# A change to a kernel

A Trainium2 kernel in raw Bass for eight cores. Each change is traced through the code before it is run; then its result is given, and at the end why.

## The inputs

From the reference program:

~~~python
D_MODEL = 1024
BATCH = 8
SEQ = 2048
DEPTH = 2
DEC_BATCH = 32
DEC_SEQ = 4
PAST_LEN = 16384
N_A_LAYERS = DEPTH // 2
N_B_LAYERS = DEPTH - N_A_LAYERS
GLA_HEADS = 4
GLA_QK = D_MODEL // 2
GLA_V = D_MODEL
GLA_DK = GLA_QK // GLA_HEADS
GLA_DV = GLA_V // GLA_HEADS
GLA_RANK = 16
GLA_TAU = 16.0
GLA_CHUNK = 64
GLA_IN = 2 * GLA_QK + GLA_V + GLA_RANK + GLA_V
GLA_NORM_EPS = 1e-6
DIL_HEADS = 16
DIL_HD = D_MODEL // DIL_HEADS
DIL_WINDOWS = (128, 512, 2048)
DIL_DILATIONS = (1, 4, 16)
N_GROUPS = len(DIL_WINDOWS)
MAX_WINDOW = max(DIL_WINDOWS)
DIL_SCALE = DIL_HD ** -0.5
ROPE_THETA = 10000.0
D_FF = 2816
FFN_RES = 0.5
ALPHA = (2 * DEPTH) ** 0.25
BETA = (8 * DEPTH) ** -0.25
LN_EPS = 1e-5
N_MOD = 9
def setup_inputs(seed: int = 0) -> dict:
    key = jax.random.key(seed)
    ks = iter(jax.random.split(key, 32))
    def nrm(shape, s):
        return jax.random.normal(next(ks), shape, jnp.float32) * s
    wb = min(MAX_WINDOW, PAST_LEN)
    return {
        'x_prompt': nrm((BATCH, SEQ, D_MODEL), 1.0),
        'x_sample': nrm((DEC_BATCH, DEC_SEQ, D_MODEL), 1.0),
        'state_gla': nrm((N_A_LAYERS, DEC_BATCH, GLA_HEADS, GLA_DK, GLA_DV), 1.0),
        'cache_k': nrm((DEC_BATCH, wb, DIL_HEADS, DIL_HD), 1.0),
        'cache_v': nrm((DEC_BATCH, wb, DIL_HEADS, DIL_HD), 1.0),
        'c_prompt': nrm((BATCH, D_MODEL), 1.0),
        'c_sample': nrm((DEC_BATCH, D_MODEL), 1.0),
        'w_ada': nrm((DEPTH, D_MODEL, N_MOD * D_MODEL), 0.01),
        'b_ada': nrm((DEPTH, N_MOD * D_MODEL), 0.01),
        'ln_g': 1.0 + nrm((DEPTH, 3, D_MODEL), 0.02),
        'ln_b': nrm((DEPTH, 3, D_MODEL), 0.02),
        'w_ffn1_up': nrm((DEPTH, D_MODEL, 2 * D_FF), D_MODEL ** -0.5),
        'w_ffn1_down': nrm((DEPTH, D_FF, D_MODEL), D_FF ** -0.5 * BETA),
        'w_ffn2_up': nrm((DEPTH, D_MODEL, 2 * D_FF), D_MODEL ** -0.5),
        'w_ffn2_down': nrm((DEPTH, D_FF, D_MODEL), D_FF ** -0.5 * BETA),
        'w_in_a': nrm((N_A_LAYERS, D_MODEL, GLA_IN), D_MODEL ** -0.5),
        'w_gate2_a': nrm((N_A_LAYERS, GLA_RANK, GLA_QK), GLA_RANK ** -0.5),
        'b_gate_a': nrm((N_A_LAYERS, GLA_QK), 0.1),
        'g_onorm_a': 1.0 + nrm((N_A_LAYERS, GLA_DV), 0.02),
        'w_out_a': nrm((N_A_LAYERS, GLA_V, D_MODEL), GLA_V ** -0.5 * BETA),
        'w_ada_kv': nrm((D_MODEL, 2 * D_MODEL), 0.01),
        'b_ada_kv': nrm((2 * D_MODEL,), 0.01),
        'w_kv': nrm((D_MODEL, 2 * DIL_HEADS * DIL_HD), D_MODEL ** -0.5),
        'w_q_b': nrm((N_B_LAYERS, D_MODEL, N_GROUPS * DIL_HEADS * DIL_HD), D_MODEL ** -0.5),
        'w_out_b': nrm((N_B_LAYERS, DIL_HEADS * DIL_HD, D_MODEL), (DIL_HEADS * DIL_HD) ** -0.5 * BETA),
    }
~~~

## The kernel

This version passes the check below. Parts that the changes do not touch are left out, as marked.

~~~python
import numpy as np
from contextlib import ExitStack
import concourse.bass as bass
import concourse.mybir as mybir
from concourse.bass_utils import run_bass_kernel_spmd
F32 = mybir.dt.float32
BF16 = mybir.dt.bfloat16
I8 = mybir.dt.int8
AF = mybir.ActivationFunctionType
ALU = mybir.AluOpType
AX = mybir.AxisListType
D = 1024
KC = 8
T = 2048
NSMP = 16
NT = T + NSMP
DFF = 2816
NJ = 22
ALPHA = (2 * 2) ** 0.25
LN_EPS = 1e-5
EPSP = LN_EPS / (ALPHA * ALPHA)
GLA_IN = 3088
BIG = 3.38e38
DKS = 128 ** -0.5
HALVES = [[(0, 512), (512, 512)], [(1024, 512), (1536, 512), (2048, 16)]]
TILES = [(0, 512), (512, 512), (1024, 512), (1536, 512), (2048, 16)]
VT_TILES = [(i * 128, 128) for i in range(16)] + [(2048, 16)]
LOS = [lo for lo, n in TILES]
FFN_LI = (0, 2, 3, 5)
GLA_LI = 1
ATT_LI = 4
def mk(ap, dims):
    return bass.AP(ap.tensor, ap.offset, [list(d) for d in dims])
def split_last(ap, a, b):
    d = list(ap.ap)
    st, c = d[-1]
    assert c == a * b
    return mk(ap, d[:-1] + [(st * b, a), (st, b)])
def bcast_last(ap, n):
    return mk(ap, list(ap.ap) + [(0, n)])
def cols(ap, c0, dims):
    v = ap[:, c0:c0 + 1]
    return mk(v, [v.ap[0]] + list(dims))
def by_token(ap, n):
    return mk(ap, list(ap.ap)[:-1] + [(1, 32), (32, 4), (128, 4)]) if n == 512 else ap
def tok_order(ap, n):
    return mk(ap, list(ap.ap)[:-1] + [(16, 32), (4, 4), (1, 4)]) if n == 512 else ap
UP = {}
RES = {}
LNT = {}
for f_ in range(4):
    for hi_, tiles_ in enumerate(HALVES):
        for j_ in range(NJ):
            for lo_, n_ in tiles_:
                UP[f_, hi_, j_, lo_] = len(UP)
for li_ in range(6):
    if li_ in FFN_LI:
        for tiles_ in HALVES:
            for c_ in range(KC):
                for lo_, n_ in tiles_:
                    RES[li_, lo_, c_] = len(RES)
    else:
        for lo_ in LOS:
            for c_ in range(KC):
                RES[li_, lo_, c_] = len(RES)
    for lo_ in LOS:
        LNT[li_, lo_] = len(LNT)
def xn_no(li, lo, c):
    return LNT[li, lo] * KC + c
QU = [(c_, g_, lo_, n_) for tiles_ in HALVES for c_ in range(KC) for g_ in range(3) for lo_, n_ in tiles_]
QN = {(c_, g_, lo_): i_ for i_, (c_, g_, lo_, n_) in enumerate(QU)}
NQ0 = KC * 3 * 2
NSTEP = KC * 4 * 2
NSET = 3 * NSTEP
NSU = 32
MOD = {}
for li_ in (0, 1, 2, "kv", 3):
    for lo_ in LOS[:4]:
        for k_ in range(KC):
            MOD[li_, lo_, k_] = len(MOD)
for k_ in range(KC):
    for lo_ in LOS[:2]:
        MOD["q", lo_, k_] = len(MOD)
for key_, los_ in (("q", LOS[2:4]), (5, LOS[2:4])):
    for lo_ in los_:
        for k_ in range(KC):
            MOD[key_, lo_, k_] = len(MOD)
SMOD = {key_: i_ for i_, key_ in enumerate((0, 1, 2, "kv", 3, "q", 5))}
def build_program():
    nc = bass.Bass("TRN2", target_bir_lowering=False)
    es = ExitStack()
    def din(name, shape, dt=F32):
        return nc.dram_tensor(name, list(shape), dt, kind="ExternalInput").ap()
    def dout(name, shape, dt=F32):
        return nc.dram_tensor(name, list(shape), dt, kind="ExternalOutput").ap()
# ... lines 96 to 126 left out
    kscr = nc.dram_tensor("kscr", [KC, 128, T], BF16, kind="Internal").ap()
    vscr = nc.dram_tensor("vscr", [NT, 1536], BF16, kind="Internal").ap()
    qscr = nc.dram_tensor("qscr", [KC, 4, 128, 1536], BF16, kind="Internal").ap()
    st_s = dout("st_s", [4, 128, 4, 256])
    def sb(name, shape, dt):
        return es.enter_context(nc.sbuf_tensor(name, list(shape), dt))[:]
    def ps(name, shape, dt):
        return es.enter_context(nc.psum_tensor(name, list(shape), dt))[:]
    def sem(name):
        return es.enter_context(nc.semaphore(name))
    def at(name, off, shape, dt):
        if off == 0:
            with nc.sbuf_tensor(name, list(shape), dt) as t:
                return t[:]
        with nc.sbuf_tensor("gap_" + name, [128, off], I8):
            with nc.sbuf_tensor(name, list(shape), dt) as t:
                return t[:]
# ... lines 144 to 153 left out
    qbd = sb("qbd", [128, KC, 4, 24], BF16)
    qs_t = mk(cin_sb, [cin_sb.ap[0], (16, 2), (1, 16)])
    psF = ps("psF", [128, 8, 512], F32)
    psB = psF[:, 7, :].bitcast(BF16)
# ... lines 158 to 167 left out
    d_wup = [sem("d_wup0"), sem("d_wup1"), sem("d_wup2")]
# ... lines 169 to 185 left out
    d_qz = [sem("d_qz0"), sem("d_qz1")]
    d_kt = [sem("d_kt0"), sem("d_kt1")]
    d_msk = sem("d_msk")
    d_ck = [sem("d_ck0"), sem("d_ck1")]
# ... lines 190 to 245 left out
    a_sq = sem("a_sq")
    v_ss = sem("v_ss")
    a_rs4 = sem("a_rs4")
    v_rs4 = sem("v_rs4")
    v_on = sem("v_on")
    p_ont = sem("p_ont")
    v_sr = sem("v_sr")
    v_vst1 = sem("v_vst1")
    p_kp = sem("p_kp")
    a_xb = sem("a_xb")
    p_sw = sem("p_sw")
    v_kt1 = sem("v_kt1")
    v_kt2 = sem("v_kt2")
    v_ko = sem("v_ko")
    a_kb = sem("a_kb")
    p_vp = sem("p_vp")
    a_vo = sem("a_vo")
    v_vb = sem("v_vb")
    p_qp = sem("p_qp")
    a_qxb = sem("a_qxb")
    p_qsw = sem("p_qsw")
    v_qt1 = sem("v_qt1")
    v_qt2 = sem("v_qt2")
    g_qo = sem("g_qo")
    v_qs = sem("v_qs")
    g_init = sem("g_init")
    p_s = sem("p_s")
    a_p = sem("a_p")
    v_mk = sem("v_mk")
    p_vv = sem("p_vv")
    a_nl = sem("a_nl")
    v_nm = sem("v_nm")
    p_ckt = sem("p_ckt")
    v_ckt = sem("v_ckt")
    p_cs = sem("p_cs")
    a_cp = sem("a_cp")
    v_cm = sem("v_cm")
    v_cg = sem("v_cg")
    p_co = sem("p_co")
    v_crd = sem("v_crd")
    v_co = sem("v_co")
    wada_buf = [at("wada%d" % i, i * 18432, [128, KC, 1152], BF16) for i in range(2)]
    f_h0 = at("f_h0", 0, [128, KC, 1024], BF16)
    f_h1 = at("f_h1", 0, [128, KC, 1040], BF16)
    f_g = at("f_g", 16640, [128, NJ, 1040], BF16)
    f_wdn = [at("f_wdn%d" % i, 62400 + i * 5632, [128, NJ, 128], BF16) for i in range(2)]
    f_wup = [at("f_wup%d" % i, 73664 + i * 4096, [128, 2, KC, 128], BF16) for i in range(3)]
    f_z = [at("f_z%d" % i, 85952 + i * 1024, [128, 512], BF16) for i in range(6)]
    f_sa = [at("f_sa%d" % i, 92096 + i * 2048, [128, 512], F32) for i in range(2)]
    f_mu, f_va, f_rs = {}, {}, {}
    for i, pair in enumerate(((0, 1024), (512, 1536))):
        for j, (nm, dct) in enumerate((("f_mu", f_mu), ("f_va", f_va), ("f_rs", f_rs))):
            dct[pair[0]] = dct[pair[1]] = at(nm + str(i), 96192 + (i * 3 + j) * 2048, [128, 512], F32)
# ... lines 299 to 333 left out
    k_vst = [at("k_vst%d" % i, 67840 + i * 3072, [128, KC, 192], BF16) for i in range(2)]
    k_wada = [at("k_wada%d" % i, 73984 + i * 6144, [128, KC, 384], BF16) for i in range(2)]
    k_xb = [at("k_xb%d" % i, 86272 + i * 1024, [128, 512], BF16) for i in range(2)]
    k_cos = at("k_cos", 88320, [128, NT], F32)
    k_sin = at("k_sin", 96576, [128, NT], F32)
    k_t1 = at("k_t1", 104832, [128, 512], F32)
    k_t2 = at("k_t2", 106880, [128, 512], F32)
    k_out = [at("k_out%d" % i, 108928 + i * 2048, [128, 512], F32) for i in range(2)]
    k_vout = at("k_vout", 113024, [128, 1024], F32)
    k_tmp16 = at("k_tmp16", 117120, [128, KC, 16], F32)
    q_h0 = f_h0
    q_h1 = at("q_h1", 16640, [128, KC, 1040], BF16)
    q_w = [at("q_w%d" % i, 113280 + i * 6144 if i < 2 else 33280 + (i - 2) * 6144, [128, KC, 384], BF16) for i in range(KC)]
    q_xb = [at("q_xb%d" % i, 70144 + i * 1024, [128, 512], BF16) for i in range(2)]
    q_t1 = [at("q_t1%d" % i, 72192 + i * 2048, [128, 512], F32) for i in range(2)]
    q_t2 = [at("q_t2%d" % i, 76288 + i * 2048, [128, 512], F32) for i in range(2)]
    q_st = [at("q_st%d" % i, 80384 + i * 1024, [128, 512], BF16) for i in range(4)]
    q_cs1 = at("q_cs1", 84480, [128, 2, 1040], F32)
    q_cs0 = at("q_cs0", 125568, [128, 2, 1024], F32)
    oT = {0: at("oT0", 0, [128, KC, 512], BF16), 512: at("oT1", 8192, [128, KC, 512], BF16),
          T: at("oTs", 16384, [128, KC, 16], BF16),
          1024: at("oT2", 16640, [128, KC, 512], BF16), 1536: at("oT3", 24832, [128, KC, 512], BF16)}
    t_msk = at("t_msk", 33280, [128, 1408], BF16)
    t_kt = [at("t_kt0", 133760, [128, T], BF16), at("t_kt1", 36096, [128, T], BF16)]
    t_v = [at("t_v0", 92800, [128, 3, 16, 192], BF16), at("t_v1", 40192, [128, 3, 16, 192], BF16)]
    t_nf = at("t_nf", 62208, [128, 512], F32)
    t_qz = [[at("t_qz0%d" % i, 125568 + i * 3072, [128, 3, 512], BF16) for i in range(2)],
            [at("t_qz1%d" % i, 66304 + i * 3072, [128, 3, 512], BF16) for i in range(2)]]
    t_P = [at("t_P%d" % i, 84480 + i * 2048, [128, 1024], BF16) for i in range(4)]
    c_kt = [at("c_kt%d" % i, 58624 + i * 1792, [128, 896], BF16) for i in range(2)]
    c_P = [at("c_P%d" % i, 81856 + i * 768, [128, 192], F32) for i in range(2)]
    c_pg = [at("c_pg%d" % i, 83392 + i * 128, [128, 8, 8], BF16) for i in range(2)]
    c_rd = at("c_rd", 83648, [128, 8], F32)
    c_k = [at("c_k%d" % i, 111232 + i * 7168, [128, 7, 256], BF16) for i in range(2)]
    c_v = [at("c_v%d" % i, 111232 + i * 7168 + 3584, [128, 7, 256], BF16) for i in range(2)]
    c_vn = at("c_vn", 131712, [16, KC, 128], BF16)
    o_w = at("o_w", 92800, [128, KC, 1024], BF16)
    o_mu = [at("o_mu%d" % i, 111232 + i * 6144, [128, 512], F32) for i in range(2)]
    o_va = [at("o_va%d" % i, 113280 + i * 6144, [128, 512], F32) for i in range(2)]
    o_rs = [at("o_rs%d" % i, 115328 + i * 6144, [128, 512], F32) for i in range(2)]
    o_t = [at("o_t%d" % i, 123520 + i * 2048, [128, 512], F32) for i in range(2)]
    o_tmp16 = at("o_tmp16", 127616, [128, KC, 16], F32)
    ADA1_END = 24
    wada1_w = [k_wada[i % 2] for i in range(ADA1_END)]
    def bank(b, n, p=128):
        return psF[0:p, b, 0:n]
    def ln_bufs(li, lo, n):
        if li in FFN_LI:
            return f_mu[lo][:, 0:n], f_va[lo][:, 0:n], f_rs[lo][:, 0:n], f_t
        if li == GLA_LI:
            return g_tf[3][:, 0:n], g_tf[4][:, 0:n], g_tf[5][:, 0:n], (g_tf[6], g_tf[7])
        p = (lo // 512) % 2
        return o_mu[p][:, 0:n], o_va[p][:, 0:n], o_rs[p][:, 0:n], o_t
    def z_bufs(li, i, lo, n):
        zb = g_z if li == GLA_LI else f_z
        zb, zq = zb[(i % 3) * 2], zb[(i % 3) * 2 + 1]
        return zb[:, 0:n], (zq[:, 0:n] if lo < T else zb[:, n:2 * n]), (None if lo < T else zb[:, 0:2 * n])
    def stat_banks(li, lo, n):
        if lo >= T:
            return psF[:, 6, 0:n], psF[:, 6, n:2 * n]
        p = (lo // 512) % 2 if li != GLA_LI else 0
        return psF[:, 2 * p, 0:n], psF[:, 2 * p + 1, 0:n]
    def y_bank(li, i, n):
        return psF[:, (2 if li == GLA_LI else 4) + i % 2, 0:n]
    def pe_stat(e, li, lo, n, c):
        i = RES[li, lo, c]
        zb, zq, both = z_bufs(li, i, lo, n)
        mu, e2 = stat_banks(li, lo, n)
        e.wait_ge(a_z, i + 1)
        if lo >= T:
            e.matmul(psF[:, 6, 0:2 * n], lhsT=ones_b, rhs=both, start=(c == 0), stop=(c == KC - 1)).then_inc(p_stat, 1)
            return
        e.matmul(mu, lhsT=ones_b, rhs=zb, start=(c == 0), stop=(c == KC - 1))
        e.matmul(e2, lhsT=ones_b, rhs=zq, start=(c == 0), stop=(c == KC - 1)).then_inc(p_stat, 1)
    def dve_res(e, li, lo, n, c, mod_t, g_oc):
        i = RES[li, lo, c]
        Y = y_bank(li, i, n)
# ... lines 411 to 421 left out
    def act_z(e, li, lo, n, c):
        i = RES[li, lo, c]
        zb, zq, _ = z_bufs(li, i, lo, n)
        xs = x[:, c, lo:lo + n]
        e.wait_ge(v_res, i + 1)
        if i >= 3:
            e.wait_ge(p_stat, i - 2)
        e.activation(out=zb, in_=xs, func=AF.Identity)
        e.activation(out=zq, in_=xs, func=AF.Square).then_inc(a_z, 1)
    def act_ln_stats(e, li, lo, n):
        L = LNT[li, lo]
        mu, va, rs, _ = ln_bufs(li, lo, n)
        mu_ps, e2_ps = stat_banks(li, lo, n)
        e.wait_ge(p_stat, RES[li, lo, KC - 1] + 1)
        e.activation(out=mu, in_=mu_ps, func=AF.Identity)
        e.activation(out=va, in_=mu_ps, func=AF.Square).then_inc(a_mu, 1)
        e.wait_ge(v_var, L + 1)
        e.activation(out=rs, in_=va, func=AF.Ln, bias=EPSP, scale=1.0).then_inc(a_sd, 1)
        e.wait_ge(a_sd, L + 1)
        e.activation(out=rs, in_=rs, func=AF.Exp, scale=-0.5).then_inc(a_rs, 1)
    def dve_ln_stats(e, li, lo, n):
        L = LNT[li, lo]
        mu, va, rs, _ = ln_bufs(li, lo, n)
        mu_ps, e2_ps = stat_banks(li, lo, n)
        e.wait_ge(a_mu, L + 1)
        e.tensor_tensor(out=va, in0=e2_ps, in1=va, op=ALU.subtract).then_inc(v_var, 1)
    def dve_ln_x(e, li, lo, n, c):
        i = xn_no(li, lo, c)
        mu, va, rs, tb = ln_bufs(li, lo, n)
        t1 = tb[i % 2][:, 0:n]
        xs = x[:, c, lo:lo + n]
        e.wait_ge(a_rs, LNT[li, lo] + 1)
        if i >= 2:
            e.wait_ge(a_xn, i - 1)
        e.tensor_tensor(out=t1, in0=xs, in1=mu, op=ALU.subtract).then_inc(v_t1, 1)
        e.wait_ge(v_t1, i + 1)
        e.tensor_tensor(out=t1, in0=t1, in1=rs, op=ALU.mult).then_inc(v_t2, 1)
    def act_ln_x(e, li, lo, n, c):
        i = xn_no(li, lo, c)
        tb = ln_bufs(li, lo, n)[3]
        e.wait_ge(v_t2, i + 1)
        xs, t = x[:, c, lo:lo + n], tb[i % 2][:, 0:n]
        if li == GLA_LI:
            xs, t = by_token(xs, n), tok_order(t, n)
        e.activation(out=xs, in_=t, func=AF.Identity, bias=lnp_sb[:, 1, li, c:c + 1],
                     scale=lnp_sb[:, 0, li, c:c + 1]).then_inc(a_xn, 1)
    def act_mod1(e, dst, lo, n, k, mod_t, sh_oc, sc_oc, li_before):
        if li_before is not None:
            e.wait_ge(a_xn, xn_no(li_before, lo, k) + 1)
        e.activation(out=dst[:, k, :], in_=x[:, k, lo:lo + n], func=AF.Identity, bias=mod_t[:, sh_oc + k, 0:1],
                     scale=mod_t[:, sc_oc + k, 0:1]).then_inc(a_mod, 1)
    def dve_mod1(e, dst, lo, n, k, mod_t, sh_oc, sc_oc, li_before):
        e.wait_ge(a_xn, xn_no(li_before, lo, k) + 1)
        e.tensor_scalar(out=dst[:, k, :], in0=x[:, k, lo:lo + n], scalar1=mod_t[:, sc_oc + k, 0:1], scalar2=mod_t[:, sh_oc + k, 0:1],
                        op0=ALU.mult, op1=ALU.add).then_inc(v_mod, 1)
    def act_mod(e, dst, lo, n, mod_t, sh_oc, sc_oc, li_before):
        for k in range(KC):
            act_mod1(e, dst, lo, n, k, mod_t, sh_oc, sc_oc, li_before)
    def dve_smod(e, dst, mod_t, sh_oc, sc_oc, key, tmp):
        i_ = x[:, :, T:NT]
        e.tensor_tensor(out=split_last(tmp, 4, 4), in0=split_last(i_, 4, 4), in1=bcast_last(mod_t[:, sc_oc:sc_oc + 8, 1:5], 4), op=ALU.mult).then_inc(v_smod, 1)
        e.wait_ge(v_smod, 2 * SMOD[key] + 1)
        e.tensor_tensor(out=split_last(dst, 4, 4), in0=split_last(tmp, 4, 4), in1=bcast_last(mod_t[:, sh_oc:sh_oc + 8, 1:5], 4), op=ALU.add).then_inc(v_smod, 1)
    def pe_wait_mod(e, key, lo):
        if key == 5 and lo < 1024:
            e.wait_ge(v_mod, KC * (lo // 512 + 1))
        elif lo < T:
            e.wait_ge(a_mod, MOD[key, lo, KC - 1] + 1)
        else:
            e.wait_ge(v_smod, 2 * SMOD[key] + 2)
    def sp_prologue(e):
        e.dma_start(out=x, in_=xin).then_inc(d_x, 16)
        e.dma_start(out=cin_sb, in_=cin).then_inc(d_cin, 16)
        e.dma_start(out=lnp_sb, in_=lnp).then_inc(d_const, 16)
        e.dma_start(out=bada_sb, in_=b_ada).then_inc(d_const, 16)
        e.dma_start(out=badakv_sb, in_=b_adakv).then_inc(d_const, 16)
    def pool_prologue(e):
        e.dma_start(out=cstb, in_=cstb_d).then_inc(d_cstb, 16)
        for i in range(10):
            if i >= 2:
                e.wait_ge(p_ada, i - 1)
            if i < 8:
                e.dma_start(out=wada_buf[i % 2], in_=w_ada[0, i]).then_inc(d_wada[i % 2], 16)
            else:
                e.dma_start(out=wada_buf[i % 2][:, :, 0:1024], in_=w_adakv[i - 8]).then_inc(d_wada[i % 2], 16)
    def act_prologue(e):
        e.wait_ge(d_cin, 16)
        e.activation(out=sct, in_=cin_sb, func=AF.Silu).then_inc(s_sct, 1)
    def pe_prologue(e):
        e.wait_ge(s_sct, 1)
        for i in range(10):
            e.wait_ge(d_wada[i % 2], 16 * (i // 2 + 1))
            nol, b, oc0 = (9, 0, i * 9) if i < 8 else (8, 2, (i - 8) * 8)
            for ol in range(nol):
                o = psF[:, b, (oc0 + ol) * 5:(oc0 + ol) * 5 + 5]
                for k in range(KC):
                    m = e.matmul(o, lhsT=wada_buf[i % 2][:, k, ol * 128:(ol + 1) * 128], rhs=sct[:, k, :], start=(k == 0), stop=(k == KC - 1))
            m.then_inc(p_ada, 1)
    def dve_derive(e, mo, s, n0):
        for i, coef in ((1, None), (4, None), (7, None), (2, 0.5 / ALPHA), (5, 1.0 / ALPHA), (8, 0.5 / ALPHA)):
            v = mo[:, i * 8:(i + 1) * 8, :]
            if i == 1:
                e.wait_ge(s, n0)
            if coef is None:
                e.tensor_scalar_add(out=v, in0=v, scalar1=1.0).then_inc(s, 1)
            else:
                e.tensor_scalar(out=v, in0=v, scalar1=1.0, scalar2=coef, op0=ALU.add, op1=ALU.mult).then_inc(s, 1)
    def dve_prologue(e):
        e.wait_ge(d_const, 48)
        e.wait_ge(p_ada, 8)
        pv = mk(psF[:, 0, 0:360], [psF[:, 0, 0:360].ap[0], (5, 72), (1, 5)])
        e.tensor_tensor(out=mods[:, 0], in0=pv, in1=bcast_last(bada_sb[:, 0, :], 5), op=ALU.add).then_inc(v_mods, 1)
        dve_derive(e, mods[:, 0], v_mods, 1)
        e.wait_ge(p_ada, 10)
        pv = mk(psF[:, 2, 0:80], [psF[:, 2, 0:80].ap[0], (5, 16), (1, 5)])
        e.tensor_tensor(out=modkv, in0=pv, in1=bcast_last(badakv_sb, 5), op=ALU.add).then_inc(v_modkv, 1)
        e.wait_ge(v_modkv, 1)
        v = modkv[:, 8:16, :]
        e.tensor_scalar_add(out=v, in0=v, scalar1=1.0).then_inc(v_modkv, 1)
    def ffn_mods(f):
        sh, sc, g = (0, 8, 16) if f % 2 == 0 else (48, 56, 64)
        return mods[:, f // 2], sh, sc, g
    def wup_no(f, hi, j):
        return (f * 2 + hi) * NJ + j
    def wdn_no(f, hi, c):
        return (f * 2 + hi) * KC + c
    def pool_ffn(e, f):
        for hi in range(2):
            for j in range(NJ):
                i = wup_no(f, hi, j)
                if hi == 0:
                    pool_ffn_enter(e, f, j)
                if i >= 3 and (hi > 0 or j >= 3):
                    pf, ph, pj = (f, hi, j - 3) if j >= 3 else (f, hi - 1, j - 3 + NJ)
                    e.wait_ge(p_upu, UP[pf, ph, pj, HALVES[ph][-1][0]] + 1)
                e.dma_start(out=f_wup[i % 3], in_=w_up[f, j]).then_inc(d_wup[i % 3], 16)
            for c in range(KC):
                i = wdn_no(f, hi, c)
                if c >= 2 or hi > 0:
                    ph, pc = (hi, c - 2) if c >= 2 else (hi - 1, c - 2 + KC)
                    e.wait_ge(p_y, RES[FFN_LI[f], HALVES[ph][-1][0], pc] + 1)
                e.dma_start(out=f_wdn[i % 2], in_=w_dn[f, c]).then_inc(d_wdn[i % 2], 16)
    def pool_ffn_enter(e, f, j):
        if f == 1 and j == 0:
            e.wait_ge(p_ont, 20)
        elif f == 2 and j == 0:
            e.wait_ge(p_vp, 17)
            e.wait_ge(p_sw, 40)
            for s, n in ((d_kscr[0], 16), (d_kscr[1], 16), (d_vscr[0], 9), (d_vscr[1], 8)):
                e.wait_ge(s, 16 * n)
        elif f == 3 and j == 0:
            for i in range(4):
                e.wait_ge(d_qst[i], 16 * 24)
        elif f == 3 and j == 2:
            e.wait_ge(v_co, 2 * NSU)
            e.wait_ge(v_nm, NSTEP)
    def pe_ffn(e, f):
        li = FFN_LI[f]
        for hi, tiles in enumerate(HALVES):
            h0 = tiles[0][0]
            f_h = (f_h0, f_h1)[hi]
            for j in range(NJ):
                w = wup_no(f, hi, j)
                wt = f_wup[w % 3]
                e.wait_ge(d_wup[w % 3], 16 * (w // 3 + 1))
                for lo, n in tiles:
                    u = UP[f, hi, j, lo]
                    if j == 0:
                        pe_wait_mod(e, li, lo)
                        if hi == 1 and lo == 1024:
                            e.wait_ge(a_mu, LNT[li, 512] + 1)
                            e.wait_ge(v_var, LNT[li, 512] + 1)
                        if hi == 0 and lo == 0 and f == 0:
                            e.wait_ge(v_modkv, 2)
                        if hi == 0 and lo == 0 and f > 0:
                            pe_ffn_enter(e, f)
                    if u >= 2:
                        e.wait_ge(a_silu, u - 1)
# ... lines 600 to 610 left out
            for c in range(KC):
                w = wdn_no(f, hi, c)
                e.wait_ge(d_wdn[w % 2], 16 * (w // 2 + 1))
                for lo, n in tiles:
                    i = RES[li, lo, c]
                    Y = y_bank(li, i, n)
# ... lines 617 to 638 left out
    def ln_left(li):
        los = LOS[2:] if li in FFN_LI else LOS[3:]
        return [(li, lo, 512 if lo < T else 16, c) for lo in los for c in range(KC)]
# ... lines 642 to 644 left out
        before = {0: None, 1: GLA_LI, 2: 2, 3: ATT_LI}[f]
# ... lines 646 to 722 left out
    def gt(ti):
        lo, n = TILES[ti]
        return lo, n, (4 if lo >= T else 128)
# ... lines 726 to 831 left out
    def pe_chunk(e, ti, ck):
# ... lines 833 to 836 left out
        S_ = g_sbf[g % 2]
# ... lines 838 to 857 left out
        else:
            e.wait_ge(v_ginit, 3)
        o_ps = mk(psF[0:nt, 4, :], [psF[0:nt, 4, :].ap[0], (256, 4), (1, 256)])
        for h in range(4):
            e.matmul(o_ps[:, h, :], lhsT=A_[0:nt, h, 0:nt], rhs=g_v[0:nt, ck, h * 256:(h + 1) * 256], start=True, stop=False)
# ... lines 863 to 867 left out
        else:
            e.wait_ge(v_s, 4 * g)
        u_ps = mk(psF[:, 2, :], [psF[:, 2, :].ap[0], (256, 4), (1, 256)])
        for h in range(4):
            m = e.matmul(u_ps[:, h, :], lhsT=K_[0:nt, h, :], rhs=g_v[0:nt, ck, h * 256:(h + 1) * 256], start=True, stop=True)
# ... lines 873 to 877 left out
    def act_gla(e):
        li = GLA_LI
        for ti in range(5):
# ... lines 881 to 885 left out
            for h in range(4):
# ... lines 887 to 902 left out
                cl = ctok
                src_ = mk(tq[:, cl - 1:cl], [tq[:, cl - 1:cl].ap[0], (cl, 4)])
                if ti > 0 and h == 0:
                    e.wait_ge(v_s, 16 * ti)
                e.wait_ge(a_tq, gh + 1)
                e.activation(out=g_el[:, h, :], in_=src_, func=AF.Identity).then_inc(a_el, 1)
            for ck in range(4):
                e.wait_ge(p_v, 4 * ti + ck + 1)
                vp = mk(psF[0:ctok, 0, :], [psF[0:ctok, 0, :].ap[0], (1, 1024)])
                e.activation(out=g_v[0:ctok, ck, :], in_=vp, func=AF.Identity).then_inc(a_v, 1)
            for c in range(KC):
# ... lines 914 to 926 left out
    def act_chunk(e, ti, ck):
        lo, n, nt = gt(ti)
        g = 4 * ti + ck
        e.wait_ge(p_kt, g + 1)
        pb = mk(psB[0:nt, 0:512], [psB[0:nt, 0:512].ap[0], (128, 4), (1, 128)])
        e.activation(out=g_kt[g % 2][0:nt], in_=pb, func=AF.Identity).then_inc(a_kt, 1)
        for h in range(4):
# ... lines 934 to 944 left out
        e.wait_ge(p_o, g + 1)
        o_ps = mk(psF[0:nt, 4, :], [psF[0:nt, 4, :].ap[0], (256, 4), (1, 256)])
        sqv = g_sq[0:nt]
        if g > 0:
# ... lines 949 to 984 left out
    def dve_chunk(e, ti, ck):
# ... lines 986 to 990 left out
        if g >= 2:
            e.wait_ge(p_o, g - 1)
        cm = mk(causal_f[0:nt, 0:nt], [causal_f[0:nt, 0:nt].ap[0], (0, 4), (1, nt)])
        e.tensor_tensor(out=g_at[g % 2][0:nt, :, 0:nt], in0=mk(atp, [atp.ap[0], (128, 4), (1, nt)]), in1=cm, op=ALU.mult).then_inc(v_at, 1)
        u_ps = mk(psF[:, 2, :], [psF[:, 2, :].ap[0], (256, 4), (1, 256)])
        e.wait_ge(p_u, g + 1)
        for h in range(4):
# ... lines 998 to 1003 left out
        e.reciprocal(out=g_rs4[0:nt, :], in_=g_rs4[0:nt, :]).then_inc(v_rs4, 1)
        o_ps = mk(psF[0:nt, 4, :], [psF[0:nt, 4, :].ap[0], (256, 4), (1, 256)])
        e.wait_ge(v_rs4, g + 1)
        if g >= 2:
# ... lines 1008 to 1010 left out
        m.then_inc(v_on, 1)
        pbv = mk(psB[:, 0:1], [psB[:, 0:1].ap[0], (128, KC), (1, nt)])
        srv = g_sr[:, :, cs]
        e.wait_ge(p_ont, g + 1)
        e.tensor_tensor(out=srv, in0=pbv, in1=srv, op=ALU.mult).then_inc(v_sr, 1)
    KV_UNITS = [(c, lo, n) for c in range(KC) for lo, n in TILES]
    KST = {(c, lo): i for i, (c, lo) in enumerate((c, lo) for c in range(KC) for lo in LOS[:4])}
    def pool_kv(e):
        e.wait_ge(p_y, RES[2, T, KC - 1] + 1)
        e.dma_start(out=k_w, in_=w_kv_d).then_inc(d_wkv, 16)
        for i in range(ADA1_END):
            if i >= 2:
                e.wait_ge(p_ada1, i - 1)
            pc, sp_ = divmod(i, 3)
            e.dma_start(out=wada1_w[i], in_=w_ada[1, pc][:, :, sp_ * 384:(sp_ + 1) * 384]).then_inc(d_wada1[i % 2], 16)
    def sp_kv(e):
# ... lines 1027 to 1029 left out
        for u in range(40):
            if u > 0:
                sp_kv_store(e, u - 1)
            if u % 2 == 1 and u // 2 < 17:
# ... lines 1034 to 1037 left out
                e.wait_ge(v_vb, vi + 1)
                e.dma_start(out=vscr_rows(lo, nt), in_=mk(k_vst[vi % 2][0:nt], [k_vst[vi % 2][0:nt].ap[0], (1, 1536)])).then_inc(d_vscr[vi % 2], 16)
        sp_kv_store(e, 39)
    def vscr_rows(lo, nt):
        if nt < 128:
            return vscr[lo:lo + nt, :]
        return bass.AP(vscr.tensor, int(vscr.offset) + (lo // 512 * 512 + lo // 128 % 4) * 1536, [[4 * 1536, 4], [16 * 1536, 32], [1, 1536]])
    def sp_kv_store(e, u):
        c, lo, n = KV_UNITS[u]
        e.wait_ge(v_ko, u + 1)
        e.dma_start(out=k_fm[:, c, lo:lo + n], in_=k_out[u % 2][:, 0:n]).then_inc(d_kout[u % 2], 16)
        if lo < T:
            i = KST[c, lo]
            e.wait_ge(a_kb, u + 1)
            e.dma_start(out=kscr[c, :, lo:lo + n], in_=k_st[i % 2]).then_inc(d_kscr[i % 2], 16)
# ... lines 1053 to 1075 left out
    def pe_kv_swap(e, u):
        c, lo, n = KV_UNITS[u]
        e.wait_ge(a_xb, u + 1)
        if u >= 2:
            e.wait_ge(v_kt2, u - 1)
        e.matmul(bank(4 + u % 2, n), lhsT=pswap_b, rhs=k_xb[u % 2][:, 0:n], start=True, stop=True).then_inc(p_sw, 1)
    def pe_kv_v(e, vi):
        lo, nt = VT_TILES[vi]
        if vi == 0:
            for lo_ in LOS:
                pe_wait_mod(e, "kv", lo_)
        else:
            e.wait_ge(a_vo, vi)
            e.wait_ge(v_vb, vi)
        for hf in range(2):
            for k in range(KC):
                m = e.matmul(psF[0:nt, 2 + hf, :], lhsT=k_h[:, k, lo:lo + nt], rhs=k_w[:, k, 1024 + hf * 512:1024 + (hf + 1) * 512], start=(k == 0), stop=(k == KC - 1))
        m.then_inc(p_vp, 1)
    def act_kv(e):
        for lo, n in TILES[:4]:
            act_mod(e, k_h[:, :, lo:lo + n], lo, n, modkv, 0, 8, 2)
        for u, (c, lo, n) in enumerate(KV_UNITS):
# ... lines 1098 to 1103 left out
            if u % 2 == 1 and u // 2 < 17:
# ... lines 1105 to 1107 left out
                if vi > 0:
                    e.wait_ge(d_vout, 16 * vi)
                vp = mk(psF[0:nt, 2, :], [psF[0:nt, 2, :].ap[0], (1, 1024)])
                e.activation(out=k_vout[0:nt, :], in_=vp, func=AF.Identity).then_inc(a_vo, 1)
        act_kv_kb(e, 39)
    def act_kv_kb(e, u):
        c, lo, n = KV_UNITS[u]
        kb = ks_all[:, c, :]
        e.wait_ge(v_ko, u + 1)
        if lo < T:
            i = KST[c, lo]
            kb = k_st[i % 2]
            if i >= 2:
                e.wait_ge(d_kscr[i % 2], 16 * (i // 2))
        e.activation(out=tok_order(kb, n), in_=by_token(k_out[u % 2][:, 0:n], n), func=AF.Identity).then_inc(a_kb, 1)
    def dve_kv(e):
# ... lines 1124 to 1128 left out
        for u in range(40):
            if u > 0:
                dve_kv_rope(e, u - 1)
            if u == ADA1_END:
                e.wait_ge(p_ada1, ADA1_END)
                pv = mk(psF[:, 6, 0:360], [psF[:, 6, 0:360].ap[0], (5, 72), (1, 5)])
                e.tensor_tensor(out=mods[:, 1], in0=pv, in1=bcast_last(bada_sb[:, 1, :], 5), op=ALU.add).then_inc(v_mod1, 1)
                dve_derive(e, mods[:, 1], v_mod1, 1)
            if u % 2 == 1 and u // 2 < 17:
# ... lines 1138 to 1143 left out
                else:
                    e.wait_ge(v_vst1, 2)
                vp = mk(psF[0:nt, 2, :], [psF[0:nt, 2, :].ap[0], (128, KC), (64, 2), (1, 64)])
                vo = k_vst[vi % 2][0:nt]
                e.tensor_copy(out=mk(vo, [vo.ap[0], (192, KC), (128, 2), (1, 64)]), in_=vp).then_inc(v_vb, 1)
        dve_kv_rope(e, 39)
    def dve_kv_rope(e, u):
# ... lines 1151 to 1163 left out
    def pool_q(e):
        e.memset(qbd, 0.0).then_inc(g_init, 1)
        for c in range(KC):
            if c == 0:
# ... lines 1168 to 1171 left out
            e.dma_start(out=q_w[c], in_=w_q_d[c]).then_inc(d_wq[c], 16)
        for u, (c, g, lo, n) in enumerate(QU):
            if u == QN[5, 0, 1024]:
                e.wait_ge(p_qp, QN[2, 2, T] + 1)
                e.dma_start(out=t_msk, in_=msk_d).then_inc(d_msk, 16)
                e.wait_ge(g_qo, QST[5, 0, 1024])
                pool_att_init(e, 0)
                e.wait_ge(g_init, 3)
            if lo < T:
                i = QST[c, g, lo]
# ... lines 1182 to 1188 left out
    QST = {(c, g, lo): i for i, (c, g, lo) in enumerate((c, g, lo) for c, g, lo, n in QU if lo < T)}
    def sp_q(e):
# ... lines 1191 to 1194 left out
        for i in range(2):
            e.dma_start(out=q_cs1[:, i, :], in_=ropet[i][:, 1024:NT]).then_inc(d_cs[1], 16)
        for u, (c, g, lo, n) in enumerate(QU):
            if u == NQ0 + 12:
                sp_att_first(e)
# ... lines 1200 to 1203 left out
    QBANK = (4, 5, 7)
    def pe_q(e):
        for u, (c, g, lo, n) in enumerate(QU):
            first = lo in (0, 1024)
            if g == 0:
# ... lines 1209 to 1220 left out
            if u > 0:
                pe_q_swap(e, u - 1)
        pe_q_swap(e, len(QU) - 1)
    def pe_q_swap(e, u):
        n = QU[u][3]
        e.wait_ge(a_qxb, u + 1)
        if u >= 2:
            e.wait_ge(v_qt2, u - 1)
        elif u == 0:
            e.wait_ge(a_mu, LNT[3, 1024] + 1)
            e.wait_ge(v_var, LNT[3, 1024] + 1)
        e.matmul(bank(u % 2, n), lhsT=pswap_b, rhs=q_xb[u % 2][:, 0:n], start=True, stop=True).then_inc(p_qsw, 1)
    def act_q(e):
        left = ln_left(3)
        for u, (c, g, lo, n) in enumerate(QU):
            e.wait_ge(p_qp, u + 1)
            if u >= 2:
                e.wait_ge(p_qsw, u - 1)
            e.activation(out=q_xb[u % 2][:, 0:n], in_=bank(QBANK[u % 3], n), func=AF.Identity).then_inc(a_qxb, 1)
            if u % 2 == 0 and u > 0 and left:
                li, lo_, n_, c_ = left.pop(0)
                act_ln_x(e, li, lo_, n_, c_)
                if lo_ < T:
                    act_mod1(e, q_h1[:, :, lo_ - 1024:lo_ - 1024 + n_], lo_, n_, c_, mods[:, 1], 24, 32, li)
    def dve_q(e):
        left = ln_left(3)
        for u, (c, g, lo, n) in enumerate(QU):
            if u == 0:
                e.wait_ge(d_cs[0], 32)
# ... lines 1250 to 1254 left out
            if u % 2 == 1 and left:
                dve_ln_x(e, *left.pop(0))
                if not left:
                    e.wait_ge(a_xn, xn_no(3, T, KC - 1) + 1)
                    dve_smod(e, q_h1[:, :, 1024:1040], mods[:, 1], 24, 32, "q", tmp16)
        dve_q_t2(e, len(QU) - 1)
    def q_cs(u, i):
        c, g, lo, n = QU[u]
        return q_cs0[:, i, lo:lo + n] if u < NQ0 else q_cs1[:, i, lo - 1024:lo - 1024 + n]
    def q_t(u, i):
        c, g, lo, n = QU[u]
        return (q_t1, q_t2)[i][QST[c, g, lo] % 2] if lo < T else qs_t[:, i, :]
    def dve_q_t1(e, u):
        c, g, lo, n = QU[u]
        e.wait_ge(a_qxb, u + 1)
        if lo < T and QST[c, g, lo] >= 2:
            e.wait_ge(g_qo, QST[c, g, lo] - 1)
        elif lo >= T and u > NQ0 + 2:
            e.wait_ge(v_qs, 2 * (c * 3 + g))
        e.tensor_tensor(out=q_t(u, 0), in0=bank(QBANK[u % 3], n), in1=q_cs(u, 0), op=ALU.mult).then_inc(v_qt1, 1)
    def dve_q_t2(e, u):
        c, g, lo, n = QU[u]
        e.wait_ge(p_qsw, u + 1)
        e.tensor_tensor(out=q_t(u, 1), in0=bank(u % 2, n), in1=q_cs(u, 1), op=ALU.mult).then_inc(v_qt2, 1)
        if lo >= T:
            e.wait_ge(v_qt1, u + 1)
            e.wait_ge(v_qt2, u + 1)
            if c == 0 and g == 0:
                e.wait_ge(g_init, 1)
            for hh in range(2):
                r = slice(hh * 64, hh * 64 + 64)
                e.tensor_tensor(out=qbd[r, c, :, hh * 12 + g * 4:hh * 12 + g * 4 + 4], in0=split_last(qs_t[r, 0, :], 4, 4), in1=split_last(qs_t[r, 1, :], 4, 4), op=ALU.add).then_inc(v_qs, 1)
    def att_step(st):
        return st // 8, st // 2 % 4, st % 2
    def pool_att_init(e, par):
        if par == 0:
            e.wait_ge(v_qt1, NQ0)
            e.wait_ge(v_qt2, NQ0)
        else:
            e.wait_ge(p_qsw, len(QU))
        e.memset(t_qz[par][0][64:128], 0.0).then_inc(g_init, 1)
        e.memset(t_qz[par][1][0:64], 0.0).then_inc(g_init, 1)
    def pool_att(e):
        for j in range(16):
            s, q = j // 4, j % 4
            if j == 0:
                e.wait_ge(p_qp, len(QU))
            if j >= 2:
                e.wait_ge(p_co, 2 * (j - 1))
            for cache, dst in ((cache_k, c_k[j % 2]), (cache_v, c_v[j % 2])):
                o = int(cache[s].offset) + q * 256
                for t in range(4):
                    src = bass.AP(cache.tensor, o + t * 1024, [[16 * 1024, 32], [512 * 1024, 3], [1, 256]])
                    e.dma_start(out=dst[t * 32:(t + 1) * 32, 0:3, :], in_=src).then_inc(d_ck[j % 2], 16)
                src = bass.AP(cache.tensor, o + 1536 * 1024, [[1024, 128], [128 * 1024, 4], [1, 256]])
                e.dma_start(out=dst[:, 3:7, :], in_=src).then_inc(d_ck[j % 2], 16)
        e.wait_ge(p_vv, 24 * 7)
        e.dma_start(out=o_w, in_=w_ob_d).then_inc(d_wob, 16)
    def sp_kvload(e, c, part):
        vt = t_v[c % 2]
        o = int(vscr.offset) + c * 192
        if part == 0:
            e.dma_start(out=t_kt[c % 2], in_=kscr[c]).then_inc(d_kt[c % 2], 16)
            e.dma_start(out=vt[:, 0, :, :], in_=bass.AP(vscr.tensor, o, [[1536, 128], [128 * 1536, 16], [1, 192]])).then_inc(d_vpm[c % 2], 16)
        elif part == 1:
            for r in range(4):
                src = bass.AP(vscr.tensor, o + r * 1536, [[4 * 1536, 128], [512 * 1536, 4], [1, 192]])
                e.dma_start(out=vt[:, 1, r * 4:(r + 1) * 4, :], in_=src).then_inc(d_vpm[c % 2], 16)
        else:
            e.dma_start(out=vt[:, 2, :, :], in_=bass.AP(vscr.tensor, o, [[16 * 1536, 128], [1536, 16], [1, 192]])).then_inc(d_vpm[c % 2], 16)
    def sp_qload(e, i):
        c, w = i // 4, i % 4
        for g in range(3):
            k = QST[c, g, w * 512]
            e.wait_ge(d_qst[k % 4], 16 * (k // 4 + 1))
        for hh in range(2):
            r = slice(hh * 64, hh * 64 + 64)
            dst = t_qz[i % 2][hh][r]
            e.dma_start(out=mk(dst, [dst.ap[0], (1, 1536)]), in_=qscr[c, w, r]).then_inc(d_qz[i % 2], 16)
    def sp_att_first(e):
        e.wait_ge(a_xn, xn_no(3, T, KC - 1) + 1)
        e.wait_ge(v_qt1, NQ0)
        e.wait_ge(v_qt2, NQ0)
        for part in range(3):
            sp_kvload(e, 0, part)
        sp_qload(e, 0)
        for hh in range(2):
            src = bass.AP(vscr.tensor, int(vscr.offset) + T * 1536 + hh * 128, [[1536, 16], [192, KC], [1, 64]])
            e.dma_start(out=c_vn[:, :, hh * 64:hh * 64 + 64], in_=src).then_inc(d_vn, 16)
    def sp_att(e):
        e.wait_ge(p_qsw, len(QU))
        for i in range(1, 32):
            if i >= 2:
                e.wait_ge(p_s, 6 * (i - 1))
            sp_qload(e, i)
            if i % 4 > 0 and i // 4 < 7:
                if i % 4 == 1 and i > 1:
                    e.wait_ge(p_vv, 24 * (i // 4))
                sp_kvload(e, i // 4 + 1, i % 4 - 1)
    def att_mms(st, j):
        c, w, hh = att_step(st)
        K = t_kt[c % 2]
        q0 = (32, 16)
        if j == 0:
            b = [(128, 256, 0, 4 * w, (0, 16)), (384, 128, 0, 4 * w + 3, (24, 8)), (512, 256, 0, 4 * w + 1, (8, 16)), (768, 256, 0, 4 * w + 2, (16, 16))]
            if w > 0:
                b.insert(0, (0, 128, 0, 4 * w - 1, (0, 8)))
            return [(o, n, g, t, cols(K, t * 128, [(1, 128)]), q[0], [q0, (1, q[1])]) for o, n, g, t, q in b]
        if j == 1:
            ws = (w, w - 1) if w > 0 else (w,)
            return [(i * 512 + s * 128, 128, 1, s * 4 + wk, cols(K, wk * 512 + s, [(4, 128)]), s * 128, [(1, 128)]) for i, wk in enumerate(ws) for s in range(4)]
        return [(r * 32, 32, 2, r % 4 * 4 + r // 4, cols(K, r % 4 * 4 + r // 4, [(16, 128)]), r * 32, [(1, 32)]) for r in range(16)]
    def att_cols(st, j):
        w = st // 2 % 4
        return (128 if w == 0 else 0, 1024) if j == 0 else (0, 512 if w == 0 or j == 2 else 1024)
    def slot(n, lo, hi):
        v = psF[:, 2 * (n % 2) + lo // 512, lo % 512:lo % 512 + 1]
        return mk(v, [v.ap[0], (1, hi - lo)])
    def pe_att(e):
        e.wait_ge(v_qt1, len(QU))
        e.wait_ge(v_qt2, len(QU))
        for n in range(NSET + 2):
            if n < NSET:
                pe_att_s(e, n)
            if n >= 2:
                m = n - 2
                pe_att_v(e, m)
                if m % 6 == 0:
                    pe_smp_t(e, m // 6)
                elif m % 6 == 2:
                    pe_smp_s(e, m // 6)
                elif m % 6 == 5:
                    pe_smp_v(e, m // 6)
    def pe_att_s(e, n):
        st, j = divmod(n, 3)
        c, w, hh = att_step(st)
        if st % 8 == 0 and j == 0:
            e.wait_ge(d_kt[c % 2], 16 * (c // 2 + 1))
        if hh == 0 and j == 0:
            i = st // 2
            e.wait_ge(d_qz[i % 2], 32 * (i // 2 + 1))
            if i < 2:
                e.wait_ge(g_init, 3 + 2 * i)
        if n >= 2:
            e.wait_ge(a_p, n - 1)
        Q = t_qz[st // 2 % 2][hh]
        for o, nn, g, t, kk, qc, dims in att_mms(st, j):
            m = e.matmul(slot(n, o, o + nn), lhsT=kk, rhs=cols(Q[:, g, :], qc, dims), start=True, stop=True)
        m.then_inc(p_s, 1)
    def pe_att_v(e, n):
        st, j = divmod(n, 3)
        c, w, hh = att_step(st)
        if st % 8 == 0 and j == 0:
            e.wait_ge(d_vpm[c % 2], 96 * (c // 2 + 1))
        if j == 0 and st >= 2:
            e.wait_ge(v_nm, st - 1)
        e.wait_ge(v_mk, n + 1)
        acc = psF[:, 4 + st % 2, :]
        P = t_P[n % 4]
        for i, (o, nn, g, t, kk, qc, dims) in enumerate(att_mms(st, j)):
            m = e.matmul(cols(acc, qc, dims), lhsT=t_v[c % 2][:, g, t, hh * 64:hh * 64 + 128], rhs=P[:, o:o + nn], start=(j == 0 and i == 0), stop=(j == 2 and i == 15), skip_group_check=True)
        m.then_inc(p_vv, 1)
    def act_att(e):
        for n in range(NSET + 3):
            if n < NSET:
                st, j = divmod(n, 3)
                e.wait_ge(p_s, n + 1)
                if n >= 4:
                    e.wait_ge(p_vv, n - 3)
                lo, hi = att_cols(st, j)
# ... lines 1425 to 1429 left out
    def heads(st):
        return (slice(0, 64), slice(64, 128)) if st % 2 == 0 else (slice(64, 128), slice(0, 64))
    def act_att_n(e, st):
        num, den = heads(st)
        nf = t_nf[num]
        e.wait_ge(p_vv, 3 * st + 3)
        if st >= 2:
            e.wait_ge(v_nm, st - 1)
        e.activation(out=nf, in_=psF[den, 4 + st % 2, :], func=AF.Ln).then_inc(a_nl, 1)
        e.wait_ge(a_nl, 2 * st + 1)
        e.activation(out=nf, in_=nf, func=AF.Exp, scale=-1.0).then_inc(a_nl, 1)
    def dve_att(e):
        e.wait_ge(d_msk, 16)
        for n in range(NSET + 3):
            if n < NSET:
                dve_att_m(e, n)
            if n % 3 == 2 and n >= 5:
                dve_att_n(e, (n - 5) // 3)
            if n % 6 == 3 and n < NSET:
                dve_smp_k(e, n // 6)
            if n % 6 == 5:
# ... lines 1451 to 1453 left out
    def dve_att_m(e, n):
        st, j = divmod(n, 3)
        w = st // 2 % 4
        lo, hi = att_cols(st, j)
        P = t_P[n % 4]
# ... lines 1459 to 1462 left out
        elif j == 1:
            a = (hi - lo) // 512
            pv, mv = mk(P, [p0, (512, a), (128, 4), (1, 128)]), mk(t_msk[:, 1024:1025], [m0, (128, a), (0, 4), (1, 128)])
        else:
            pv, mv = mk(P, [p0, (32, 16), (1, 32)]), mk(t_msk[:, 1280 + 32 * w:1281 + 32 * w], [m0, (0, 16), (1, 32)])
        e.wait_ge(a_p, n + 1)
        e.tensor_tensor(out=pv, in0=pv, in1=mv, op=ALU.min).then_inc(v_mk, 1)
    def dve_att_n(e, st):
        c, w, hh = att_step(st)
        e.wait_ge(a_nl, 2 * st + 2)
        num = heads(st)[0]
        e.tensor_tensor(out=oT[w * 512][num, c, :], in0=psF[num, 4 + st % 2, :], in1=t_nf[num], op=ALU.mult).then_inc(v_nm, 1)
    def pe_smp_t(e, u):
        j = u // 2
        if u % 2 == 0:
            e.wait_ge(d_ck[j % 2], 160 * (j // 2 + 1))
        if u > 0:
            e.wait_ge(v_ckt, u)
        for tile in range(7):
            m = e.transpose(psB[:, tile * 128:(tile + 1) * 128], c_k[j % 2][:, tile, u % 2 * 128:u % 2 * 128 + 128], ident_b)
        m.then_inc(p_ckt, 1)
    def dve_smp_k(e, u):
        e.wait_ge(p_ckt, u + 1)
        if u >= 2:
            e.wait_ge(p_cs, u - 1)
        e.tensor_copy(out=c_kt[u % 2], in_=psB[:, 0:896]).then_inc(v_ckt, 1)
    def pe_smp_s(e, u):
        s, c = u // 8, u % 8
        if u == 0:
            e.wait_ge(v_qs, 48)
        e.wait_ge(v_ckt, u + 1)
        if u > 0:
            e.wait_ge(v_co, 2 * u)
        q = qbd[:, c, s, :]
        for tile in range(7):
            e.matmul(psF[:, 6, tile * 24:tile * 24 + 24], lhsT=c_kt[u % 2][:, tile * 128:(tile + 1) * 128], rhs=q, start=True, stop=True)
        e.matmul(psF[0:16, 6, 168:192], lhsT=ks_all[:, c, :], rhs=q, start=True, stop=True).then_inc(p_cs, 1)
    def act_smp(e, u):
        e.wait_ge(p_cs, u + 1)
        if u >= 2:
            e.wait_ge(v_cg, u - 1)
        elif u == 0:
            for d in d_qst:
                e.wait_ge(d, 16 * 24)
        e.activation(out=c_P[u % 2], in_=psF[:, 6, 0:192], func=AF.Exp, scale=0.125).then_inc(a_cp, 1)
    def dve_smp_m(e, u):
        s = u // 8
        P = c_P[u % 2]
        e.wait_ge(a_cp, u + 1)
        e.tensor_tensor(out=P, in0=P, in1=masks_b[:, s * 192:(s + 1) * 192], op=ALU.min).then_inc(v_cm, 1)
        e.wait_ge(v_cm, u + 1)
        if u >= 2:
            e.wait_ge(p_co, u - 1)
        with nc.allow_low_precision(reason="3-term fp32 sum rounded once to the bf16 matmul operand"):
            e.tensor_reduce(out=mk(c_pg[u % 2], [c_pg[u % 2].ap[0], (4, 16), (1, 4)]), in_=mk(P, [P.ap[0], (12, 16), (1, 4), (4, 3)]), axis=AX.X, op=ALU.add).then_inc(v_cg, 1)
    def pe_smp_v(e, u):
        c = u % 8
# ... lines 1520 to 1530 left out
    def dve_smp_o(e, u):
        s, c = u // 8, u % 8
        e.wait_ge(p_co, u + 1)
        if u > 0:
            e.wait_ge(v_co, 2 * u)
        e.reciprocal(out=c_rd, in_=psF[:, 6, 200:208]).then_inc(v_crd, 1)
        e.wait_ge(v_crd, u + 1)
        for hh in range(2):
            r = slice(hh * 64, hh * 64 + 64)
            e.tensor_tensor(out=oT[T][r, c, 4 * s:4 * s + 4], in0=psF[r, 6, 192 + hh * 4:196 + hh * 4], in1=c_rd[r, hh * 4:hh * 4 + 4], op=ALU.mult).then_inc(v_co, 1)
# ... lines 1541 to 1562 left out
    def act_out(e):
        li = ATT_LI
        for ti, (lo, n) in enumerate(TILES):
            for c in range(KC):
                act_z(e, li, lo, n, c)
                if 0 < ti < 4:
                    act_ln_x(e, li, LOS[ti - 1], 512, c)
            act_ln_stats(e, li, lo, n)
# ... lines 1571 to 1583 left out
    def sp_end(e):
        e.wait_ge(a_xn, xn_no(5, T, KC - 1) + 1)
        e.dma_start(out=y_fm, in_=x).then_inc(d_y, 16)
        e.wait_ge(d_y, 16)
        e.wait_ge(d_stp, 16)
        e.wait_ge(d_sout, 64)
        for s in d_kout:
            e.wait_ge(s, 16 * 20)
        e.wait_ge(d_vout, 16 * 17)
    block = es.enter_context(nc.Block())
    @block.tensor
    def pe_program(e):
        e.wait_ge(d_cstb, 16)
        pe_prologue(e)
        pe_ffn(e, 0)
        pe_gla(e)
        pe_ffn(e, 1)
        pe_kv(e)
        pe_ffn(e, 2)
        pe_q(e)
        pe_att(e)
        pe_out(e)
        pe_ffn(e, 3)
    @block.scalar
    def act_program(e):
        act_prologue(e)
        act_ffn(e, 0)
        act_gla(e)
        act_ffn(e, 1)
        act_kv(e)
        act_ffn(e, 2)
        act_q(e)
        act_att(e)
        act_out(e)
        act_ffn(e, 3)
    @block.vector
    def dve_program(e):
        dve_prologue(e)
        dve_ffn(e, 0)
        dve_gla(e)
        dve_ffn(e, 1)
        dve_kv(e)
        dve_ffn(e, 2)
        dve_q(e)
        dve_att(e)
        dve_out(e)
        dve_ffn(e, 3)
    @block.gpsimd
    def pool_program(e):
        pool_prologue(e)
        pool_ffn(e, 0)
        pool_gla(e)
        pool_ffn(e, 1)
        pool_kv(e)
        pool_ffn(e, 2)
        pool_q(e)
        pool_att(e)
        pool_ffn(e, 3)
    @block.sync
    def sp_program(e):
        sp_prologue(e)
        sp_gla(e)
        sp_kv(e)
        sp_q(e)
        sp_att(e)
        sp_end(e)
    es.close()
    return nc
def _order():
    c = np.arange(T)
    return c // 512 * 512 + 16 * (c % 32) + 4 * (c // 32 % 4) + c // 128 % 4
def _prep_inputs(inp):
# ... lines 1656 to 1736 left out
    pos = np.concatenate([np.arange(T), np.tile(16384 + np.arange(4), 4)]).astype(f)
# ... lines 1738 to 1766 left out
_NC_CACHE = {}
# ... lines 1768 to 1792 left out
~~~

## The check

Each version is built for the chip and then run in the instruction-level simulator with its race detector on. The run must end, and the outputs must be finite and agree with the reference within bounds. A version can fail by a data race, a semaphore race, a deadlock, NaN or inf, wrong values, a read of memory that it has not written, or a refusal by the build. The simulator fills memory that was never written with NaN and refuses most reads of bytes that still belong to an earlier tile.

## Change 1, to the kernel above

~~~diff
--- before.py
+++ after.py
@@ -269,6 +269,7 @@
     g_qo = sem("g_qo")
     v_qs = sem("v_qs")
     g_init = sem("g_init")
+    g_k2 = sem("g_k2")
     p_s = sem("p_s")
     a_p = sem("a_p")
     v_mk = sem("v_mk")
@@ -357,6 +358,7 @@
     t_kt = [at("t_kt0", 133760, [128, T], BF16), at("t_kt1", 36096, [128, T], BF16)]
     t_v = [at("t_v0", 92800, [128, 3, 16, 192], BF16), at("t_v1", 40192, [128, 3, 16, 192], BF16)]
     t_nf = at("t_nf", 62208, [128, 512], F32)
+    t_k2 = [at("t_k2%d" % i, 72448 + i * 4096, [128, T], BF16) for i in range(2)]
     t_qz = [[at("t_qz0%d" % i, 125568 + i * 3072, [128, 3, 512], BF16) for i in range(2)],
             [at("t_qz1%d" % i, 66304 + i * 3072, [128, 3, 512], BF16) for i in range(2)]]
     t_P = [at("t_P%d" % i, 84480 + i * 2048, [128, 1024], BF16) for i in range(4)]
@@ -1294,9 +1296,24 @@
             e.wait_ge(p_qsw, len(QU))
         e.memset(t_qz[par][0][64:128], 0.0).then_inc(g_init, 1)
         e.memset(t_qz[par][1][0:64], 0.0).then_inc(g_init, 1)
+    def pool_att_k2(e, c):
+        if c == 0:
+            e.wait_ge(g_init, 5)
+        else:
+            e.wait_ge(g_k2, c)
+        e.wait_ge(d_kt[c % 2], 16 * (c // 2 + 1))
+        if c >= 2:
+            e.wait_ge(p_s, 24 * (c - 1))
+        t = t_kt[c % 2]
+        o = t_k2[c % 2]
+        e.tensor_copy(out=mk(o, [o.ap[0], (512, 4), (128, 4), (1, 128)]), in_=mk(t, [t.ap[0], (1, 4), (4, 4), (16, 128)])).then_inc(g_k2, 1)
     def pool_att(e):
+        e.wait_ge(p_qsw, len(QU))
+        pool_att_k2(e, 0)
         for j in range(16):
             s, q = j // 4, j % 4
+            if j % 2 == 0 and j > 0:
+                pool_att_k2(e, j // 2)
             if j == 0:
                 e.wait_ge(p_qp, len(QU))
             if j >= 2:
@@ -1363,7 +1380,7 @@
         if j == 1:
             ws = (w, w - 1) if w > 0 else (w,)
             return [(i * 512 + s * 128, 128, 1, s * 4 + wk, cols(K, wk * 512 + s, [(4, 128)]), s * 128, [(1, 128)]) for i, wk in enumerate(ws) for s in range(4)]
-        return [(r * 32, 32, 2, r % 4 * 4 + r // 4, cols(K, r % 4 * 4 + r // 4, [(16, 128)]), r * 32, [(1, 32)]) for r in range(16)]
+        return [(r * 32, 32, 2, r % 4 * 4 + r // 4, t_k2[c % 2][:, r * 128:(r + 1) * 128], r * 32, [(1, 32)]) for r in range(16)]
     def att_cols(st, j):
         w = st // 2 % 4
         return (128 if w == 0 else 0, 1024) if j == 0 else (0, 512 if w == 0 or j == 2 else 1024)
@@ -1395,6 +1412,8 @@
             e.wait_ge(d_qz[i % 2], 32 * (i // 2 + 1))
             if i < 2:
                 e.wait_ge(g_init, 3 + 2 * i)
+        if st % 8 == 0 and j == 2:
+            e.wait_ge(g_k2, c + 1)
         if n >= 2:
             e.wait_ge(a_p, n - 1)
         Q = t_qz[st // 2 % 2][hh]
~~~

### Trace

1. The diff, hunk by hunk.
- A semaphore `g_k2` is added.
- Two SBUF buffers `t_k2[0]`, `t_k2[1]` are placed at fixed offsets 72448 and 76544, each [128, 2048] BF16, 4096 bytes per partition: bytes 72448..76544 and 76544..80640.
- `pool_att_k2(e, c)` is new: a GpSimd `tensor_copy` from `t_kt[c % 2]` to `t_k2[c % 2]`, incrementing `g_k2` by 1.
- `pool_att` waits on `p_qsw`, calls it for c=0, and calls it for c = j/2 at j = 2, 4, ..., 14.
- `att_mms` for j == 2 takes the stationary operand from `t_k2[c % 2]` instead of a stride-16 view of `t_kt`.
- `pe_att_s` waits `g_k2 >= c + 1` at the first j == 2 set of each c.

2. Permutation and legality. The old operand for r is column `r % 4 * 4 + r // 4`, step 16. With r = 4A + B, the copy writes `(512, 4), (128, 4), (1, 128)`, that is 512A + 128B + m = 128r + m, and reads `(1, 4), (4, 4), (16, 128)`, that is A + 4B + 16m. Since r % 4 = B and r // 4 = A, the start A + 4B agrees. For r=0 both start at 0, for r=5 (A=1, B=1) at 5, and for r=15 at 15; the last column is 15 + 16*127 = 2047, inside T. Both operands are BF16 in SBUF, which GpSimd may access, and partitions come from dim 0. The values are right if the bytes stay intact.

3. First write before first read. For c=0, n=2 on PE waits `g_k2 >= 1`. For c=3, n=74 waits 4; for c=7, n=170 waits 8. Later sets of the same c follow on PE. `g_k2` increments come only from GpSimd and each copy after c=0 waits `g_k2 >= c`, so the counts are ordered. This read closes on `e.wait_ge(g_k2, c + 1)`.

4. Source and reuse. The copy waits `d_kt[c % 2] >= 16 * (c // 2 + 1)`. Could the next load of that slot come too soon? `t_kt[(c+2) % 2]` is loaded at i = 4(c+1)+1 after `p_vv >= 24 * (c + 1)`, which needs the last S set of c, which follows the `g_k2` wait. That closes. Reuse of `t_k2[c % 2]` for c >= 2 waits `p_s >= 24 * (c - 1)`, covering sets 0..24(c-1)-1, hence every read by c-2. For c=2 that is 24, for c=7 it is 144. That closes too.

5. Can the new waits form a cycle? `pool_att_k2(c)` sits after the wait at j = 2c-1, `p_co >= 4c - 4`, so unit 4c-5, issued at m = 24c-25, before PE reaches n = 24c+2. The load of c needs `p_s` and `p_vv` of 24(c-1), also earlier. Cache loads of j = 2c are first needed at m = 24c; PE is at n = 24c+2 there and has issued that S set only after `g_k2 >= c+1`, which does not depend on those loads. For c=0, `sp_att_first` supplies `d_kt[0]`. No cycle appears.

6. Who else uses bytes 72448..80640 earlier? `q_t1` holds 72192..76288, `q_t2` 76288..80384, and `q_st0` 80384..81408. `t_qz1` ends exactly at 66304 + 6144 = 72448, and `c_P0` begins at 81856. So `t_k2[0]` covers most of `q_t1` and a little of `q_t2`; `t_k2[1]` covers the rest of `q_t2` and bytes 80384..80640 of `q_st0`. The `q_t` contents are consumed by the add behind `g_qo` (its body is left out in `pool_q`). The first copy runs after `g_init >= 5` and `p_qsw`, so nothing printed shows a hazard on `q_t`.

7. The `q_st0` overlap. `q_st` slots feed the stores into `qscr` counted by `d_qst[k % 4]`, 24 stores per slot. Slot 0's last store is k = 92, namely c=7, g=1, lo=1024. Does anything make GpSimd wait for that store's completion before `pool_att_k2(1)` writes 80384..80640? Its waits are `g_k2 >= 1` and `d_kt[1] >= 16`. The load behind `d_kt[1]` is issued by SP at i=1, after `sp_qload(1)`, which awaits only k = 1, 3, 5. SP has issued the k=92 store by then, but the Trainium skill's DMA page says that completion is not FIFO per issuing engine and that only the completion semaphore orders. ACT waits all of `d_qst` to 16 * 24 at `act_smp` u=0, but GpSimd's `p_co >= 2` wait at j=2 stands after the call. The pair, the store's read of `q_st0` and the copy's write, is unordered by the printed lines.

8. Who uses the same bytes later? FFN 3 weights: `f_wup[0]` is 73664..77760, `f_wup[1]` 77760..81856, `f_wup[2]` 81856..85952. Index `wup_no(3, 0, 0)` = 132, and 132 % 3 = 0, so j=0 writes `f_wup[0]` and j=1 writes `f_wup[1]`. These overlap `t_k2[1]` over 76544..77760 and 77760..80640, and `t_k2[0]` over 73664..76544.

9. What does GpSimd wait for before those loads? `pool_att` ends with `e.wait_ge(p_vv, 24 * 7)` = 168, then loads `o_w`. `pool_ffn_enter(e, 3, 0)` waits only `d_qst[i] >= 16 * 24`; j=1 has no entry wait; `v_nm >= NSTEP` comes at j == 2. The `p_upu` waits start at j >= 3 in the first half.

10. What is still being read then? `p_vv` 168 means sets 0..167, all of c=0..6. Head block c=7 uses `t_k2[1]` in sets n = 170, 173, ..., 191. PE runs two S sets ahead of V, so S sets up to 169 are done at `p_vv` 168; `pe_att_s(170)` through `pe_att_s(191)` are not implied. The weight loads for j=0 and j=1 therefore overwrite `t_k2[1]` while PE's c=7 matmuls read it. `t_k2[0]`, last read in c=6, is safe. Before the change these bytes had no attention reader, so the early prefetch was ordered; the new buffer gives it one, and no wait covers it.

11. Weighing. The copy, its permutation, its `g_k2` protocol and slot reuse all hold. Unordered are the copy for c=1 against the last `q_st0` store, and more substantially the FFN 3 `f_wup[0]` and `f_wup[1]` loads against c=7's reads of `t_k2[1]`. Both are missing orderings that hold on every schedule, so the race detector can find them before any output is compared. The forecast is a data race in SBUF; wrong values would only be the later consequence.

Verdict before the run: it fails with a data race (chance of passing: 4 in 100).

### Result

The version failed with a data race.

~~~text
RaceCondition: Single-core race (core 0)
WRITE(f_wup0) without proper synchronization with prior op READ(t_k21) which is PE instruction #17148, but this WRITE is only synchronized with PE instructions through #17084. The current op is SDMA packets on SWDGE queue 0 (qPoolDynamic) engines 0,1,2,3,4,5,6,7,8,9,10,11,12,13,14,15 (#403 on engine 0).
Prior Instruction I-19834 :  PE Matmult out=[dt.float32@psF_set+1024:[[4096, 128], [1, 32]]] in=[dt.bfloat16@t_qz01_set+1024:[[1536, 128], [1, 32]], dt.bfloat16@t_k21_set:[[2048, 128], [1, 128]]] start_tensor_calc=True stop_tensor_calc=True tile_size=(128, 128) tile_position=(0, 0) 
Current Instruction I-36818 :  PL DMACopy out=[dt.bfloat16@f_wup0_set:[[2048, 128], [1, 2048]]] in=[dt.float32@w_up_set+17301504:[[2048, 128], [1, 2048]]] queue=qPoolDynamic mode=Copy oob_is_err=True cce_op=AluOpType.bypass single_packet=False ant_dge_precooked=False  update:S[d_wup0]+=16
~~~

## Trying a fix

Step 10 found this fault: the SWDGE write of `f_wup0` meets PE #17148's read of `t_k21`, while the queue knows PE only through #17084. Pool must wait for all `NSET` score sets at the f=3, j=0 entry, which also covers `f_wup[1]`.

~~~diff
--- before.py
+++ after.py
@@ -575,4 +575,5 @@
             for i in range(4):
                 e.wait_ge(d_qst[i], 16 * 24)
+            e.wait_ge(p_s, NSET)
         elif f == 3 and j == 2:
             e.wait_ge(v_co, 2 * NSU)
~~~

`p_s` reaches 192 on the last score matmul, after every read of both `t_k2` buffers and, through `g_k2 >= 8`, after the last copy. All cache loads and `o_w` are issued earlier, so no cycle shows. Step 7's store is issued on SP before the `d_kt[1]` load, whose increments follow the earlier reads on each ring. The remaining risk is a later fault that the first race hid. Chance of passing: 90 in 100.

The patched version passed the check.

The run confirms that the simulator finds no race and no deadlock with the wait in place; the patched version was not run on a chip. The patch cures the fault and gives up the prefetch of the first two FFN 3 up-weight loads under c=7's score sets. The same wait could stand at the end of `pool_att`, after the `o_w` load. The forecast's "Step 7's store is issued on SP before" rests on left-out lines of `sp_q`, so it is likely.

## Why change 1 failed

Only a semaphore wait orders Pool's weight loads after PE's reads; the Trainium skill's architecture page says that engines synchronize only through semaphores. In the passing kernel these sets read `t_kt`, and no printed attention buffer occupied the first two `f_wup` slots. `f_wup[2]`, over part of `t_P` and over `c_P`, had the `v_co` and `v_nm` waits at j == 2. A chip would be harmed too: weights could land in keys still being read (not run).

The trace in hindsight. Step 10 decided it, with the byte overlap of step 8 and the waits of step 9.

Step 11 is false in "Both are missing orderings": the patched version leaves the copy for c=1 and the `q_st0` store as they were, and the check accepted it. Step 7's "unordered by the printed lines" overlooks what Pool's wait for `d_kt[1]` proves. That load is a later 128-partition DMA from SP, which the skill's DMA page spreads over 16 engines. Within one ring a later packet's write, the semaphore increment included, comes after an earlier packet's read, so the store has finished reading `q_st0` on whichever engines it used. The store's line in `sp_q` is left out, so its place there is a likely reading.

Steps 5 and 6 also lean on left-out lines, for `p_co` and for `g_init` reaching 5; the passing run supports both in the simulator.

To carry over. When a change places a buffer at a fixed offset that a later phase's prefetch also uses, compare its last read or write with what the prefetch waits for. Here the count in `e.wait_ge(p_vv, 24 * 7)` stopped one head block short.
